# A change to a kernel

A Trainium2 kernel in raw Bass. Each change is traced through the code before it is run; then its result is given, and at the end why.

## The inputs

From the reference program:

~~~python
D_MODEL = 1024
BATCH = 1
SEQ = 1024
DEPTH = 2
HEAD_DIM = 64
N_MIXERS = 4
HEADS_PER_MIXER = D_MODEL // (N_MIXERS * HEAD_DIM)
GROUP_WIDTH = HEADS_PER_MIXER * HEAD_DIM
MIX_WIDTH = N_MIXERS * GROUP_WIDTH
BLOCK = 128
NORM_EPS = 1e-6
MLA_Q_RANK = 192
MLA_KV_RANK = 128
MLA_NOPE = 32
MLA_ROPE = 32
MLA_V = HEAD_DIM
ROPE_BASE = 10000.0
DILATED_PAIRS = ((128, 1), (512, 4), (2048, 16))
DIL_ALIGN = BLOCK * 16
SWA_WINDOW = 128
SWA_KV_HEADS = 2
SWA_GROUP = HEADS_PER_MIXER // SWA_KV_HEADS
N_GROUPS = 4
EXPERTS_PER_GROUP = 8
N_EXPERTS = N_GROUPS * EXPERTS_PER_GROUP
TOP_K = 2
D_EXPERT = 256
EXPERT_BLOCK = 128
IN_SPLITS = (MLA_Q_RANK, MLA_KV_RANK, MLA_ROPE, 3 * GROUP_WIDTH, 3 * GROUP_WIDTH, HEADS_PER_MIXER, GROUP_WIDTH, 2 * SWA_KV_HEADS * HEAD_DIM)
IN_WIDTH = sum(IN_SPLITS)
kernel_name = 'hybrid_headgroup_mla_dilated_fox_swa_hmoe'
_drawn_inputs = setup_inputs
def setup_inputs(seed: int = 0) -> dict:
    key = jax.random.key(seed)
    ks = jax.random.split(key, 20)
    def nrm(k, shape, scale):
        return jax.random.normal(k, shape, jnp.float32) * scale
    def gain(k, shape):
        return 1.0 + 0.02 * jax.random.normal(k, shape, jnp.float32)
    H = HEADS_PER_MIXER
    return {
        'x': nrm(ks[0], (BATCH, SEQ, D_MODEL), 1.0),
        'norm1_g': gain(ks[1], (DEPTH, D_MODEL)),
        'w_in': nrm(ks[2], (DEPTH, D_MODEL, IN_WIDTH), D_MODEL ** -0.5),
        'mla_gcq': gain(ks[3], (DEPTH, MLA_Q_RANK)),
        'mla_gckv': gain(ks[4], (DEPTH, MLA_KV_RANK)),
        'mla_wuq': nrm(ks[5], (DEPTH, MLA_Q_RANK, H * (MLA_NOPE + MLA_ROPE)), MLA_Q_RANK ** -0.5),
        'mla_wukv': nrm(ks[6], (DEPTH, MLA_KV_RANK, H * (MLA_NOPE + MLA_V)), MLA_KV_RANK ** -0.5),
        'qk_gq': gain(ks[7], (DEPTH, N_MIXERS, HEAD_DIM)),
        'qk_gk': gain(ks[8], (DEPTH, N_MIXERS, HEAD_DIM)),
        'fox_bf': 2.0 + 0.5 * jax.random.normal(ks[9], (DEPTH, H), jnp.float32),
        'sink': nrm(ks[10], (DEPTH, H), 0.5),
        'w_o': nrm(ks[11], (DEPTH, MIX_WIDTH, D_MODEL), 0.5 * MIX_WIDTH ** -0.5),
        'norm2_g': gain(ks[12], (DEPTH, D_MODEL)),
        'w_rg': nrm(ks[13], (DEPTH, D_MODEL, N_GROUPS), D_MODEL ** -0.5),
        'b_rg': nrm(ks[14], (DEPTH, N_GROUPS), 0.01),
        'w_re': nrm(ks[15], (DEPTH, D_MODEL, N_EXPERTS), D_MODEL ** -0.5),
        'b_re': nrm(ks[16], (DEPTH, N_EXPERTS), 0.01),
        'w1': nrm(ks[17], (DEPTH, N_EXPERTS, D_MODEL, D_EXPERT), D_MODEL ** -0.5),
        'w3': nrm(ks[18], (DEPTH, N_EXPERTS, D_MODEL, D_EXPERT), D_MODEL ** -0.5),
        'w2': nrm(ks[19], (DEPTH, N_EXPERTS, D_EXPERT, D_MODEL), D_EXPERT ** -0.5),
    }
def setup_inputs(seed=0):
    import zlib
    import numpy as np
    out = dict(_drawn_inputs(seed))
    spreads = {}
    factors = {'norm1_g': 2.763,
     'mla_gcq': 6.918,
     'mla_gckv': 5.742,
     'qk_gq': 3.596,
     'qk_gk': 4.575,
     'sink': 8.0}
    for name, (base, spread) in spreads.items():
        noise = np.random.default_rng([zlib.crc32(name.encode()), seed]).standard_normal(out[name].shape)
        drawn = base * np.exp(spread * noise) if base else spread * noise
        out[name] = jnp.asarray(drawn.astype(out[name].dtype))
    for name, factor in factors.items():
        out[name] = (out[name] * factor).astype(out[name].dtype)
    return out
~~~

## The kernel

This version passes the check below. Parts that the changes do not touch are left out, as marked.

~~~python
from contextlib import ExitStack
import concourse.bass as bass
from concourse import mybir
ALU = mybir.AluOpType
ACT = mybir.ActivationFunctionType
AX = mybir.AxisListType
F32 = mybir.dt.float32
I32 = mybir.dt.int32
U32 = mybir.dt.uint32
P = 128
EPS = 1e-6
NEG = -1e30
HD = 64
HEADS = 4
MIXERS = 4
NQR, NKV, NROPE, NNOPE = 192, 128, 32, 32
GW = HEADS * HD
CHUNKS = (352, 384, 384, 384, 388, 512)
AUG = HD + 2
# ... lines 20 to 22 left out
        self.sem, self.per_pass = sem, per_pass
    def at(self, done, k):
        return done * self.per_pass + k
def trunk(nc, ins, consts, scratch, out):
    x_in = ins["x"]
    _, SEQ, D = x_in.shape
    L = ins["w_in"].shape[0]
    NT = SEQ // P
    KT = D // P
    E = ins["w1"].shape[1]
    F = ins["w1"].shape[3]
    NG = ins["w_rg"].shape[2]
    PER = E // NG
    R = NG + E
# ... lines 37 to 45 left out
    with ctx:
        def sb(name, shape, dt=F32):
            return ctx.enter_context(nc.sbuf_tensor(name, shape, dt))
# ... lines 49 to 53 left out
        bank_pairs = [ctx.enter_context(nc.psum_tensor(f"banks{b}", [P, 1024], F32)) for b in range(4)]
        banks = [bank_pairs[b // 2][:, 512 * (b % 2):512 * (b % 2) + 512] for b in range(8)]
        ident = sb("ident", [P, P])
        ones = sb("ones", [P, P])
        w_lat = sb("w_lat", [P, 1024])
        upto = sb("upto", [P, P])
        before = sb("before", [P, P])
# ... lines 61 to 76 left out
        rs = sb("rs", [P, NT, 30])
        fg = sb("fg", [P, NT, HEADS])
        fox = sb("fox", [P, 4, NT, HEADS])
# ... lines 80 to 90 left out
        with nc.Block() as block:
            @block.sync
            def _(sp):
# ... lines 94 to 104 left out
            def _(dve):
# ... lines 106 to 118 left out
        s.NT = NT
        s.PER = PER
        s.R = R
        s.SEQ = SEQ
        s.bank_pairs = bank_pairs
        s.banks = banks
        s.base_row = base_row
        s.before = before
# ... lines 127 to 133 left out
        s.fox = fox
# ... lines 135 to 148 left out
        s.ones = ones
# ... lines 150 to 158 left out
        s.rs = rs
# ... lines 160 to 165 left out
        s.upto = upto
# ... lines 167 to 192 left out
def bcast(ap, shape):
    return ap.to_broadcast(shape)
def project_signals(s):
    sig = s.counted
    NT = s.NT
# ... lines 198 to 206 left out
    g.mm = sig("projected", 6 * NT)
# ... lines 208 to 221 left out
def project(nc, s, g, layer):
    P_, NT, KT = P, s.NT, s.KT
    D = s.D
# ... lines 225 to 238 left out
    bk = s.banks
    ins = s.ins
    def blockfn(block):
        @block.sync
        def _(sp):
# ... lines 244 to 254 left out
        def _(pe):
            def transpose_x(i, j):
                pe.wait_ge(g.x[j].sem, g.x[j].at(layer, 16 * (i + 1)))
                xs = x_t[j].rearrange("p (q k) -> p k q", k=KT)
                for k in range(KT):
                    mm = pe.transpose(bk[3 + k // 4][:, (k % 4) * P:(k % 4 + 1) * P], xs[:, k, :], s.ident[:, :])
                mm.then_inc(g.xT.sem, 1)
            def tile(i, j, last):
                t = 2 * i + j
                def chunk(c):
# ... lines 265 to 273 left out
                    for k in range(KT):
                        mm = pe.matmul(bk[b][:, 0:CHUNKS[c]], uT[j][:, k, :], w_ch[c][:, k, :],
                                       start=(k == 0), stop=(k == KT - 1))
                    mm.then_inc(g.mm.sem, 1)
# ... lines 278 to 284 left out
                for n, (a, b) in enumerate(((0, 128), (128, 192), (192, 320))):
                    mm = pe.transpose(bk[5][0:b - a, n * P:(n + 1) * P], lat[j][:, a:b], s.ident[:, :])
                mm.then_inc(g.lT.sem, 1)
# ... lines 288 to 303 left out
        def _(act):
# ... lines 305 to 315 left out
            for h in range(HEADS):
                tabs.append((s.gain_a[:, h, :], gq[0].partition_broadcast(P)))
                tabs.append((s.gain_a[:, HEADS + h, :], gk[0].partition_broadcast(P)))
# ... lines 319 to 336 left out
            def tile(i, j, last):
                t = 2 * i + j
                def evac(c):
                    n = 6 * j + c
                    b = n % 3
                    act.wait_ge(g.mm.sem, g.mm.at(layer, 6 * t + c + 1))
# ... lines 343 to 345 left out
                    elif c < 3:
                        dst = pm[1][:, t, (c - 1) * 384:c * 384]
                    elif c < 5:
# ... lines 349 to 351 left out
                    if c == 4:
                        nc.scalar.activation(s.fg[:, t, :], bk[b][:, 384:388], ACT.Copy,
                                             scale=s.rx[:, j, 2:3]).then_inc(g.mo.sem, 1)
                    nc.scalar.activation(dst, bk[b][:, 0:(384 if c == 4 else CHUNKS[c])], ACT.Copy,
# ... lines 356 to 371 left out
                for n in range(3):
                    q = 64 if n == 1 else P
                    nc.scalar.activation(latT[j][0:q, n, :], bk[5][0:q, n * P:(n + 1) * P], ACT.Copy,
# ... lines 375 to 377 left out
            nc.scalar.activation(s.junk[:, 1:2], s.eps[:, 0:1], ACT.Copy).then_inc(g.mo.sem, 3)
# ... lines 379 to 385 left out
        def _(dve):
            dve.wait_ge(g.small.sem, g.small.at(layer, g.small.per_pass))
            nc.vector.tensor_scalar(s.gain_qk[0:HD, 0:MIXERS], s.gain_raw[0:HD, 0:MIXERS], HD ** -0.5, None,
                                    ALU.mult)
# ... lines 390 to 393 left out
            def evac_x(i, j):
                t = 2 * i + j
                dve.wait_ge(g.x_rt.sem, g.x_rt.at(layer, t + 1))
                nc.vector.reciprocal(s.rx[:, j, 2:3], s.rx[:, j, 1:2]).then_inc(g.x_r.sem, 1)
                dve.wait_ge(g.xT.sem, g.xT.at(layer, t + 1))
                for half in range(2):
                    nc.vector.tensor_tensor(
                        uT[j][:, 4 * half:4 * half + 4, :], bk[3 + half][:, :].rearrange("p (k n) -> p k n", k=4),
                        bcast(s.gain1[:, 4 * half:4 * half + 4].unsqueeze(2), [P, 4, P]),
                        ALU.mult).then_inc(g.uT.sem, 1)
            def tile(i, j, last):
# ... lines 405 to 408 left out
                nc.vector.reciprocal(s.rl[:, j, 2, :], s.rl[:, j, 1, :]).then_inc(g.l_r.sem, 1)
                pa = pm[0][:, t, :]
                kva = bk[7][:, 0:384].rearrange("p (h c) -> p h c", h=HEADS)
                ka = pa[:, GW:2 * GW].rearrange("p (h c) -> p h c", h=HEADS)
                dve.wait_ge(g.am.sem, g.am.at(layer, t + 1))
                dve.wait_ge(g.l_r.sem, g.l_r.at(layer, t + 1))
                nc.vector.tensor_scalar(pa[:, 0:GW], bk[6][:, 0:GW], s.rl[:, j, 2, 0:1], None,
                                        ALU.mult).then_inc(g.ao.sem, 1)
                nc.vector.tensor_scalar(ka[:, :, 0:NNOPE], kva[:, :, 0:NNOPE], s.rl[:, j, 2, 1:2], None,
                                        ALU.mult).then_inc(g.ao.sem, 1)
                nc.vector.tensor_scalar(pa[:, 2 * GW:3 * GW].rearrange("p (h c) -> p h c", h=HEADS),
                                        kva[:, :, NNOPE:NNOPE + HD], s.rl[:, j, 2, 1:2], None,
                                        ALU.mult).then_inc(g.ao.sem, 1)
                nc.vector.tensor_tensor(ka[:, :, NNOPE:HD],
                                        bcast(lat[j][:, 320:352].unsqueeze(1), [P, HEADS, NROPE]),
                                        bcast(s.ones[:, 0:NROPE].unsqueeze(1), [P, HEADS, NROPE]),
                                        ALU.mult).then_inc(g.ao.sem, 1)
# ... lines 426 to 435 left out
        def _(pool):
            wait_alone(pool, s, g.small.sem, g.small.at(layer, g.small.per_pass))
            def tile(i, j):
# ... lines 439 to 441 left out
                qk = pm[0][:, t, 0:2 * GW]
                nc.gpsimd.tensor_tensor(sqb[:, 0:512], qk, qk, ALU.mult).then_inc(g.sq.sem, 1)
                wait_alone(pool, s, g.sq.sem, g.sq.at(layer, 4 * t + 1))
                nc.gpsimd.tensor_tensor(qk, qk, s.gain_a[:, :, :].rearrange("p h c -> p (h c)"),
                                        ALU.mult).then_inc(g.rope.sem, 1)
                hv = qk.rearrange("p (h c) -> p h c", c=HD)
                x1, x2 = hv[:, :, 32:48], hv[:, :, 48:64]
                co = bcast(s.cos_sin[:, 0, t, :].unsqueeze(1), [P, 8, 16])
                si = bcast(s.cos_sin[:, 1, t, :].unsqueeze(1), [P, 8, 16])
                wait_alone(pool, s, g.rope.sem, g.rope.at(layer, 7 * t + 1))
                for a, (u, v) in enumerate(((x1, co), (x2, si), (x2, co), (x1, si))):
                    nc.gpsimd.tensor_tensor(rot[:, a], u, v, ALU.mult).then_inc(g.rope.sem, 1)
                wait_alone(pool, s, g.rope.sem, g.rope.at(layer, 7 * t + 5))
                nc.gpsimd.tensor_tensor(x1, rot[:, 0], rot[:, 1], ALU.subtract).then_inc(g.rope.sem, 1)
                nc.gpsimd.tensor_tensor(x2, rot[:, 2], rot[:, 3], ALU.add).then_inc(g.rope.sem, 1)
                for m, reads in ((1, 3), (2, 6), (3, 7)):
                    w = 512 if m < 3 else 384
                    wait_alone(pool, s, g.mo.sem, g.mo.at(layer, 7 * t + reads + 3))
                    pq = pm[m][:, t, 0:w]
                    nc.gpsimd.tensor_tensor(sqb[:, 512 * m:512 * m + w], pq, pq, ALU.mult).then_inc(g.sq.sem, 1)
            with pool.Fori(0, NT // 2) as i:
                tile(i, 0)
                tile(i, 1)
# ... lines 465 to 488 stand in the diff
    issued, upto = [], 0
    for st in steps:
        ahead = AHEAD_WINDOW if st.window else AHEAD
        end = min(len(steps), st.i + ahead + 1)
        issued.append(list(range(upto, end)))
        upto = max(upto, end)
    return steps, issued
def qk_group(st):
    return st.k - 4 if st.pair + 1 < PAIRS and 4 <= st.k < 12 else None
def mix_half(st):
    return st.k - 2 if st.pair > 0 and st.k in (2, 3) else None
def plan_ring(steps):
    ring = [("qk", (0, q)) for q in range(8)]
    for st in steps:
        if mix_half(st) is not None:
# ... lines 504 to 510 stand in the diff
    sig = s.counted
    NT = s.NT
    steps, _ = plan_steps(NT)
    n = len(steps)
    groups = sum(len(st.blocks) for st in steps)
    g = Shared()
    g.rt = sig("head_roots_taken", 1)
    g.rsr = sig("head_scales_ready", 1)
    g.fxd = sig("fox_vector_steps", 3)
    g.fxa = sig("fox_scalar_steps", 3)
    g.fxp = sig("fox_summed", 1)
    g.fxo = sig("fox_cumulated", 2)
    g.causal = sig("causal_table_loaded", 16)
    g.bias = [sig(f"bias_table_loaded{j}", 16 * 4) for j in range(2)]
    g.wo = sig("w_o_loaded", 16)
    g.stage = sig("heads_scaled", 2 * HEADS * MIXERS + 2 * HEADS)
    g.qkt = sig("qk_transposed", 8 * PAIRS)
    g.qko = sig("qkT_ready", 8 * PAIRS)
    g.lg = sig("logits_done", n)
    g.mx = sig("logits_biased", n)
# ... lines 531 to 537 stand in the diff
    g.on = sig("heads_normalised", HEADS * MIXERS)
    g.ot = sig("mix_transposed", 2 * PAIRS)
    g.oo = sig("mixT_ready", 2 * PAIRS)
    return g
def attend(nc, s, g, layer):
    NT, SEQ = s.NT, s.SEQ
    bk, pm = s.banks, s.pm
    w = s.r_win
    steps, issued = plan_steps(NT)
    ring = plan_ring(steps)
    ring_at = {name: n for n, name in enumerate(ring)}
    kinds = [kind for kind, _ in ring]
    def cut(at, n, count):
        return [w[:, at + j * n:at + (j + 1) * n] for j in range(count)]
    qs = [a.rearrange("p (t c) -> p t c", c=AUG) for a in cut(0, 528, 2)]
    ks = [a.rearrange("p (t c) -> p t c", c=AUG) for a in cut(1056, 528, 2)]
    qT, kT = cut(2112, 1024, 4), cut(6208, 1024, 4)
    weights = w[:, 10304:13376]
    pT = cut(13376, 1024, 2)
    bias = cut(15424, 1024, 2)
    o_s = w[:, 17472:18496].rearrange("p (t c) -> p t c", c=P)
    negmax, den, sinkexp, rden = (
        w[:, 18496 + 32 * n:18528 + 32 * n].rearrange("p (a b) -> p a b", a=HEADS) for n in range(4))
# ... lines 561 to 563 left out
    neg_cum, pos_cum = s.cum[:, 1], s.cum[:, 0]
    def stages_done(pair, j):
        n = 2 * pair + j + 1
        return 2 * n + 2 * min(max(n - 2 * HEADS, 0), HEADS)
    def table(st):
        if st.window:
            return bias[st.j][:, 2 * P - st.nk:2 * P]
# ... lines 571 to 576 stand in the diff
            sp.dma_start(causal, s.consts["causal"]).then_inc(g.causal.sem, 16)
            for m in (1, 3):
                if m == 3:
                    sp.wait_ge(g.on.sem, g.on.at(layer, 2 * HEADS))
                    sp.dma_start(s.w_o, s.ins["w_o"][layer].rearrange("(k p) n -> p k n", p=P)).then_inc(g.wo.sem, 16)
                for h in range(HEADS):
                    if h >= 2 or m == 3:
                        pair = 2 * m + h // 2
                        sp.wait_ge(g.mx.sem, g.mx.at(layer, 2 * NT * pair))
                    src, n = (s.consts["dilated"][h], SEQ) if m == 1 else (s.consts["window"][h], 2 * P)
# ... lines 587 to 609 stand in the diff
                wait_alone(pe, s, g.stage.sem, g.stage.at(layer, stages_done(pair, j)))
                bank = bank_for(("qk", (pair, q)))
                for t in range(4):
                    mm = pe.transpose(bank[0:K, t * P:(t + 1) * P], (qs, ks)[a][j][:, 4 * half + t, 0:K],
                                      s.ident[:, :])
                mm.then_inc(g.qkt.sem, 1)
            def transpose_mix(pair, half):
                pe.wait_ge(g.on.sem, g.on.at(layer, 2 * pair + 2))
                bank = bank_for(("mix", (pair, half)))
                for t in range(4):
                    mm = pe.transpose(bank[:, t * P:(t + 1) * P], o_s[:, 4 * half + t, :], s.ident[:, :])
                mm.then_inc(g.ot.sem, 1)
# ... lines 622 to 657 stand in the diff
                if mix_half(st) is not None:
                    transpose_mix(st.pair - 1, mix_half(st))
                if qk_group(st) is not None:
                    transpose_heads(st.pair + 1, qk_group(st))
                transpose_weights(st)
                if st.i > 0:
                    values(steps[st.i - 1])
            values(steps[-1])
            for half in range(2):
                transpose_mix(PAIRS - 1, half)
        @block.scalar
        def _(act):
            nc.scalar.activation(s.rs[:, :, :], s.ssq[:, :, :], ACT.Sqrt, scale=1.0 / HD,
                                 bias=s.eps[:, 0:1]).then_inc(g.rt.sem, 1)
            act.wait_ge(g.fxd.sem, g.fxd.at(layer, 1))
            nc.scalar.activation(s.fox[:, 1], s.fox[:, 0], ACT.Abs).then_inc(g.fxa.sem, 1)
            act.wait_ge(g.fxa.sem, g.fxa.at(layer, 1))
            nc.scalar.activation(s.fox[:, 1], s.fox[:, 1], ACT.Exp, scale=-1.0).then_inc(g.fxa.sem, 1)
            act.wait_ge(g.fxa.sem, g.fxa.at(layer, 2))
            nc.scalar.activation(s.fox[:, 2], s.fox[:, 1], ACT.Ln, bias=s.ones[:, 0:1]).then_inc(g.fxa.sem, 1)
            def exponentials(st):
                act.wait_ge(g.ng.sem, g.ng.at(layer, st.i + 1))
# ... lines 680 to 693 stand in the diff
                if st.window and st.k >= 2 * NT - 2:
                    nc.scalar.activation(sinkexp[:, st.slot, :], negmax[:, st.slot, :], ACT.Exp,
                                         bias=s.sink_b[:, st.head:st.head + 1]).then_inc(g.sk.sem, 1)
        @block.vector
        def _(dve):
# ... lines 699 to 717 stand in the diff
                for dst, col, r in ((qs[j], HD * h, 8 * m + h), (ks[j], GW + HD * kv, 8 * m + HEADS + kv)):
                    nc.vector.tensor_tensor(dst[:, :, 0:HD], pm[m][:, :, col:col + HD],
                                            bcast(s.rs[:, :, r:r + 1], [P, NT, HD]),
                                            ALU.mult).then_inc(g.stage.sem, 1)
                if m == 2:
                    nc.vector.tensor_copy(ks[j][:, :, HD:HD + 1], neg_cum[:, :, h:h + 1]).then_inc(g.stage.sem, 1)
                    nc.vector.tensor_copy(qs[j][:, :, HD + 1:AUG], pos_cum[:, :, h:h + 1]).then_inc(
                        g.stage.sem, 1)
            def evac_heads(pair, q):
                j, a, half = q // 4, q // 2 % 2, q % 2
                m = pair // 2
                K = AUG if m == 2 else HD
# ... lines 730 to 736 stand in the diff
                    dve.wait_ge(g.bias[st.j].sem,
                                g.bias[st.j].at(layer, 16 * (st.pair % 2 + 1) + (32 if st.window else 0)))
                wait_alone(dve, s, g.lg.sem, g.lg.at(layer, st.i + 1))
                behind = [x.i for x in steps[:st.i] if x.at < st.at + st.nk and st.at < x.at + x.nk]
# ... lines 741 to 747 stand in the diff
                dve.wait_ge(g.mx.sem, g.mx.at(layer, st.i + 1))
# ... lines 749 to 765 stand in the diff
                                        ALU.mult).then_inc(g.on.sem, 1)
# ... lines 767 to 778 stand in the diff
                for i in issued[st.i]:
                    bias_and_max(steps[i])
                if st.pair + 1 < PAIRS and st.k in (2, 3):
                    scale_head(st.pair + 1, st.k - 2)
                if mix_half(st) is not None:
# ... lines 784 to 789 stand in the diff
                    normalise(st.pair - 1, 1)
# ... lines 791 to 798 stand in the diff
    with eng.Fori(1, n - 1) as i:
        body(i)
    body(n - 1)
def first(i):
    return isinstance(i, int) and i == 0
def out_signals(s):
    sig = s.counted
    NT = s.NT
    half = 16 * NT // 2
    g = Shared()
    g.wr = sig("router_weights_loaded", 32)
    g.x = [sig(f"residual_loaded{j}", half) for j in range(2)]
    g.hs = [sig(f"h_stored{j}", half) for j in range(2)]
    g.xs = [sig(f"normed_stored{j}", half) for j in range(2)]
# ... lines 813 to 816 left out
    g.rt = sig("h_root_taken", NT)
# ... lines 818 to 824 left out
def out_route(nc, s, g, layer):
    NT, KT, D, R, NG = s.NT, s.KT, s.D, s.R, s.NG
    bk, pairs, ins = s.banks, s.bank_pairs, s.ins
# ... lines 828 to 839 left out
    with nc.Block() as block:
        @block.sync
        def _(sp):
# ... lines 843 to 862 left out
        def _(pe):
            def project_tile(i, j):
                t = 2 * i + j
                pe.wait_ge(g.mt.sem, g.mt.at(layer, t + 1))
                for c in range(2):
                    for k in range(KT):
                        mm = pe.matmul(bk[2 * j + c][:, :], mt[j][:, k, :], s.w_o[:, k, 512 * c:512 * c + 512],
                                       start=(k == 0), stop=(k == KT - 1))
                mm.then_inc(g.wo.sem, 1)
            def body(i):
                for j in range(2):
# ... lines 874 to 878 left out
                    for k in range(KT):
                        mm = pe.transpose(bk[4 + k // 4][:, (k % 4) * P:(k % 4 + 1) * P], xs[:, k, :], s.ident[:, :])
                    mm.then_inc(g.xt.sem, 1)
# ... lines 882 to 884 left out
                    for k in range(KT):
                        mm = pe.matmul(bk[6][:, 0:R], xnT[j][:, k, :], w_r[:, k, :], start=(k == 0),
                                       stop=(k == KT - 1))
                    mm.then_inc(g.lm.sem, 1)
# ... lines 889 to 894 left out
        def _(act):
            def body(i):
                for j in range(2):
# ... lines 898 to 904 left out
                    nc.scalar.activation(s.rx[:, j, 1:2], s.rx[:, j, 0:1], ACT.Sqrt,
                                         bias=s.eps[:, 0:1]).then_inc(g.rt.sem, 1)
                    act.wait_ge(g.r.sem, g.r.at(layer, t + 1))
                    nc.scalar.activation(xn_t[j], h_t[j], ACT.Copy, scale=s.rx[:, j, 2:3]).then_inc(g.xn.sem, 1)
            over_pairs(act, NP, body)
        @block.vector
        def _(dve):
            def stage_mix(i, j):
                nc.vector.tensor_scalar(mt[j], mixT[:, :, bass.ds((2 * i + j) * P, P)], 1.0, None,
                                        ALU.mult).then_inc(g.mt.sem, 1)
            def body(i):
                for j in range(2):
# ... lines 917 to 924 left out
                    dve.wait_ge(g.rt.sem, g.rt.at(layer, t + 1))
                    nc.vector.reciprocal(s.rx[:, j, 2:3], s.rx[:, j, 1:2]).then_inc(g.r.sem, 1)
                    dve.wait_ge(g.xt.sem, g.xt.at(layer, t + 1))
                    for half in range(2):
                        nc.vector.tensor_tensor(
                            xnT[j][:, 4 * half:4 * half + 4, :], bk[4 + half].rearrange("p (k n) -> p k n", k=4),
                            bcast(s.gain2[:, 4 * half:4 * half + 4].unsqueeze(2), [P, 4, P]),
                            ALU.mult).then_inc(g.xo.sem, 1)
# ... lines 933 to 939 left out
    sig = s.counted
# ... lines 941 to 946 left out
def route(nc, s, g, layer):
    NT, NG, PER, E = s.NT, s.NG, s.PER, s.E
    bk, lg, t_ = s.banks, s.lg, s.r_tile
    at = [0]
# ... lines 951 to 970 left out
    steps = 16 + 16 + 28
    with nc.Block() as block:
        g.v.per_pass = ROUTE_STEPS
        @block.vector
        def _(dve):
# ... lines 976 to 987 left out
            g.dg_at = link(v.tensor_tensor(dg, gl[:, :, 0:NG], bcast(gm[:, :, 0:1], [P, NT, NG]), ALU.subtract))
            link(v.tensor_copy(gif, gi[:, :, 0:1]))
            link(v.tensor_tensor(oh, bcast(s.iota[:, 0:NG].unsqueeze(1), [P, NT, NG]),
                                 bcast(gif, [P, NT, NG]), ALU.is_equal))
            link(v.tensor_scalar(oh, oh, -1.0, BIG, ALU.add, ALU.mult))
            for t in range(NT):
                link(v.tensor_tensor(masked[:, t, :].rearrange("p (g e) -> p g e", g=NG),
                                     lg[:, t, NG:NG + E].rearrange("p (g e) -> p g e", g=NG),
                                     bcast(oh[:, t, :].unsqueeze(2), [P, NG, PER]), ALU.add))
# ... lines 997 to 1029 left out
        def _(act):
# ... lines 1031 to 1035 left out
        def _(pe):
            pe.wait_ge(g.v.sem, g.v.at(layer, g.m_at))
            pe.matmul(bk[0][:, 0:NT * E], s.before[:, :], mm_.rearrange("p t e -> p (t e)"), start=True, stop=False)
            for t in range(NT - 1):
                mm = pe.matmul(bk[0][:, (t + 1) * E:NT * E], s.ones[:, :],
                               bcast(mm_[:, t:t + 1, :], [P, NT - 1 - t, E]), start=False, stop=(t == NT - 2))
            mm.then_inc(g.p.sem, 1)
            for t in range(NT):
                mm = pe.matmul(bk[1][:, 0:E], s.ones[:, :], mm_[:, t, :], start=(t == 0), stop=(t == NT - 1))
            mm.then_inc(g.p.sem, 1)
        @block.gpsimd
        def _(pool):
# ... lines 1048 to 1055 left out
def wait_alone(eng, s, sem, value):
    reg = s.wait_value[eng.engine]
    eng.reg_mov(reg, value)
    value = eng.snap(reg)
    eng.wait_ge(s.start_sets.sem, 1)
    eng.wait_ge(sem, value)
def expert_signals(s):
    sig = s.counted
    E, NT = s.E, s.NT
# ... lines 1065 to 1068 left out
    g.w2 = [sig(f"w2_loaded{j}", 8 * E) for j in range(2)]
# ... lines 1070 to 1084 left out
    g.st = [sig(f"layer_stored{j}", 8 * NT) for j in range(2)]
    return g
def experts(nc, s, g, layer, rnd):
    NT, KT, E, F, D = s.NT, s.KT, s.E, s.F, s.D
    bk, pairs, ins = s.banks, s.bank_pairs, s.ins
    w = s.r_proj
    at = [0]
# ... lines 1092 to 1095 left out
    w2 = [a.rearrange("p (k n) -> p k n", k=F // P) for a in pair_of(F // P * D)]
# ... lines 1097 to 1101 left out
    at[0] = 0
# ... lines 1103 to 1110 left out
    def count(eng):
        return eng.snap(s.rounds_done[eng.engine])
    def next_round(eng):
        eng.reg_add(s.rounds_done[eng.engine], s.rounds_done[eng.engine], 1)
    with nc.Block() as block:
        @block.sync
        def _(sp):
            done = count(sp)
            sp.dma_start(idx, table_r[rnd]).then_inc(g.ix.sem, 16)
            def body(i):
                for j in range(2):
# ... lines 1122 to 1130 left out
                    sp.dma_start(w2[j], ins["w2"][layer, e].rearrange("(k p) n -> p k n", p=P)).then_inc(
                        g.w2[j].sem, 16)
# ... lines 1133 to 1149 left out
        def _(pool):
# ... lines 1151 to 1171 left out
        def _(pe):
            done = count(pe)
            def transpose_tokens(i, j):
                pe.wait_ge(g.gx[j].sem, g.gx[j].at(done, 16 * (i + 1)))
                xs = xg[j].rearrange("p (q k) -> p k q", k=KT)
                for k in range(KT):
                    mm = pe.transpose(bk[k // 4][:, (k % 4) * P:(k % 4 + 1) * P], xs[:, k, :], s.ident[:, :])
                mm.then_inc(g.xt.sem, 1)
            def body(i):
                for j in range(2):
# ... lines 1182 to 1186 left out
                    for k in range(KT):
                        mm = pe.matmul(bk[2 + j][:, 0:2 * F], xT[j][:, k, :], w13[j][:, k, :], start=(k == 0),
                                       stop=(k == KT - 1))
                    mm.then_inc(g.hm.sem, 1)
# ... lines 1191 to 1193 left out
                    for k in range(F // P):
                        mm = pe.transpose(bk[4][:, k * P:(k + 1) * P], hid[j][:, k * P:(k + 1) * P], s.ident[:, :])
                    mm.then_inc(g.ht.sem, 1)
                    pe.wait_ge(g.ho.sem, g.ho.at(done, e + 1))
                    pe.wait_ge(g.w2[j].sem, g.w2[j].at(done, 16 * (i + 1)))
# ... lines 1199 to 1201 left out
                    for c in range(2):
                        for k in range(F // P):
                            mm = pe.matmul(bk[6 + c][:, :], hidT[j][:, k, :], w2[j][:, k, 512 * c:512 * c + 512],
                                           start=(k == 0), stop=(k == F // P - 1))
                    mm.then_inc(g.ym.sem, 1)
# ... lines 1207 to 1210 left out
        def _(act):
            done = count(act)
            def body(i):
                for j in range(2):
# ... lines 1215 to 1218 left out
                    nc.scalar.activation(hidT[j], bk[4][:, 0:F].rearrange("p (k n) -> p k n", n=P),
                                         ACT.Copy).then_inc(g.ho.sem, 1)
# ... lines 1221 to 1223 left out
                    nc.scalar.activation(y_t[j][:, 0:512], bk[6][:, :], ACT.Copy).then_inc(g.ya.sem, 1)
# ... lines 1225 to 1230 left out
        def _(dve):
            done = count(dve)
            def evac_tokens(i, j):
                e = 2 * i + j
                dve.wait_ge(g.xt.sem, g.xt.at(done, e + 1))
                for half in range(2):
                    nc.vector.tensor_tensor(
                        xT[j][:, 4 * half:4 * half + 4, :], bk[half].rearrange("p (k n) -> p k n", k=4),
                        bcast(s.gain2[:, 4 * half:4 * half + 4].unsqueeze(2), [P, 4, P]),
                        ALU.mult).then_inc(g.xo.sem, 1)
            def body(i):
                for j in range(2):
                    e = 2 * i + j
                    dve.wait_ge(g.sl.sem, g.sl.at(done, e + 1))
                    nc.vector.tensor_tensor(hid[j], sil[j], bk[2 + j][:, F:2 * F], ALU.mult).then_inc(g.hd.sem, 1)
# ... lines 1246 to 1264 left out
            for t in range(NT):
# ... lines 1266 to 1268 left out
                for k in range(2):
                    nc.vector.scalar_tensor_tensor(out=h_t[j], in0=yg[j][k], scalar=geff[:, 2 * t + k:2 * t + k + 1],
                                                   in1=h_t[j], op0=ALU.mult, op1=ALU.add).then_inc(g.ad.sem, 1)
# ... lines 1272 to 1274 left out
def tables(seq, experts_n):
    import numpy as np
    p = np.arange(P)
    nt = seq // P
# ... lines 1279 to 1283 left out
    mult = sum(((dist >= 0) & (dist <= w) & (dist % dl == 0)).astype(np.float64)
# ... lines 1285 to 1287 left out
    window = [np.where((near >= 0) & (near < P), -sl * near, NEG) for sl in slopes[:HEADS]]
# ... lines 1289 to 1323 left out
~~~

## The check

Each version is built for the chip and then run in the instruction-level simulator with its race detector on. The run must end, and the outputs must be finite and agree with the reference within bounds. A version can fail by a data race, a semaphore race, a deadlock, NaN or inf, wrong values, a read of memory that it has not written, or a refusal by the build. The simulator fills memory that was never written with NaN and refuses most reads of bytes that still belong to an earlier tile.

## Change 1, to the kernel above

~~~diff
--- before.py
+++ after.py
@@ -465,24 +465,31 @@
     with nc.Block() as block:
         blockfn(block)
 PAIRS = MIXERS * HEADS // 2
-AHEAD, AHEAD_WINDOW = 2, 4
+AHEAD, AHEAD_WINDOW = 2, 5
+RING = 3
 def key_span(m, qb):
     k0 = max(0, qb - 1) * P if m == 3 else 0
     return k0, (qb + 1) * P - k0
+def head_at(pair, k, nt):
+    return (k + (k >= nt) + pair) % 2
 class Step:
     def __init__(self, i, nt):
         self.i = i
         self.pair, k = i // (2 * nt), i % (2 * nt)
         self.k = k
         self.m = self.pair // 2
-        self.j = k % 2
-        self.qb = k // 2 if self.j == 0 else nt - 1 - k // 2
+        self.j = head_at(self.pair, k, nt)
+        self.qb = k // 2 if (k % 2 == 0) == (k < nt) else nt - 1 - k // 2
         self.head = 2 * (self.pair % 2) + self.j
         self.slot = self.head
         self.k0, self.nk = key_span(self.m, self.qb)
         self.window = self.m == 3
-        self.bank = i % 4 if self.window else 2 * (i % 2)
-        self.at = 256 * (i % 8) if self.window else 1024 * (i % 3)
+        if self.window:
+            self.bank, self.col, self.at = i // 2 % 3, 256 * (i % 2), 256 * (i % 12)
+        elif k % 2:
+            self.bank, self.col, self.at = 0, 0, 1024 * (i // 2 % 2)
+        else:
+            self.bank, self.col, self.at = 2, 0, 2048 + 512 * (i // 2 % 2)
         self.blocks = [(c, min(512, self.nk - c)) for c in range(0, self.nk, 512)]
 def plan_steps(nt):
     steps = [Step(i, nt) for i in range(2 * nt * PAIRS)]
@@ -504,7 +511,7 @@
             ring.append(("mix", (st.pair - 1, mix_half(st))))
         if qk_group(st) is not None:
             ring.append(("qk", (st.pair + 1, qk_group(st))))
-        ring += [("w", (st.i, c)) for c, _ in st.blocks]
+        ring += [("w2" if c else "w", st.i) for c, _ in st.blocks]
     ring += [("mix", (PAIRS - 1, half)) for half in range(2)]
     return ring
 def attend_signals(s):
@@ -531,7 +538,8 @@
     g.ng = sig("negmax_ready", n)
     g.ex = sig("weights_ready", n)
     g.pt = sig("weights_transposed", groups)
-    g.po = sig("weightsT_ready", groups)
+    g.po = sig("weightsT_ready", n)
+    g.pd = sig("weightsT_second_ready", groups - n)
     g.pv = sig("values_summed", n)
     g.sk = sig("sink_terms_ready", HEADS)
     g.dn = sig("denominators_ready", HEADS * (MIXERS + 1))
@@ -571,6 +579,12 @@
         return (bias[st.j] if st.m == 1 else causal)[:, SEQ - st.nk:SEQ]
     def last_group(st):
         return sum(len(x.blocks) for x in steps[:st.i + 1])
+    def seconds(st):
+        return last_group(st) - st.i - 1
+    def ring_bank(name):
+        return 3 + ring_at[name] % RING
+    def place(st, c):
+        return st.bank + c // 512, st.col
     with nc.Block() as block:
         @block.sync
         def _(sp):
@@ -587,23 +601,13 @@
                     sp.dma_start(bias[h % 2][:, 0:n], src).then_inc(g.bias[h % 2].sem, 16)
         @block.tensor
         def _(pe):
-            pe.wait_ge(g.fxd.sem, g.fxd.at(layer, 3))
-            ls = s.fox[:, 3]
-            pe.matmul(bk[6][:, 0:NT * HEADS], s.upto[:, :], ls.rearrange("p t h -> p (t h)"),
-                      start=True, stop=False)
-            for t in range(NT - 1):
-                left = NT - 1 - t
-                mm = pe.matmul(bk[6][:, (t + 1) * HEADS:NT * HEADS], s.ones[:, :],
-                               bcast(ls[:, t:t + 1, :], [P, left, HEADS]),
-                               start=False, stop=(t == NT - 2))
-            mm.then_inc(g.fxp.sem, 1)
             def bank_for(name):
                 n = ring_at[name]
-                if n >= 2:
-                    kind = kinds[n - 2]
-                    sem = {"qk": g.qko, "w": g.po, "mix": g.oo}[kind]
-                    wait_alone(pe, s, sem.sem, sem.at(layer, kinds[:n - 1].count(kind)))
-                return bk[4 + n % 2]
+                if n >= RING:
+                    kind = kinds[n - RING]
+                    sem = {"qk": g.qko, "w": g.po, "w2": g.pd, "mix": g.oo}[kind]
+                    wait_alone(pe, s, sem.sem, sem.at(layer, kinds[:n - RING + 1].count(kind)))
+                return bk[ring_bank(name)]
             def transpose_heads(pair, q):
                 j, a, half = q // 4, q // 2 % 2, q % 2
                 K = AUG if pair // 2 == 2 else HD
@@ -622,36 +626,51 @@
             def logits(st):
                 K = AUG if st.m == 2 else HD
                 pe.wait_ge(g.qko.sem, g.qko.at(layer, 8 * st.pair + 4 * st.j + 4))
-                used = {st.bank + c // 512 for c, _ in st.blocks}
-                before = [x.i for x in steps[:st.i] if used & {x.bank + c // 512 for c, _ in x.blocks}]
+                used = {place(st, c) for c, _ in st.blocks}
+                if st.window and st.i - 6 < 2 * NT * 6:
+                    used = {(bank, 256 * n) for bank, _ in used for n in range(2)}
+                before = [x.i for x in steps[:st.i] if used & {place(x, c) for c, _ in x.blocks}]
                 if before:
                     pe.wait_ge(g.mx.sem, g.mx.at(layer, before[-1] + 1))
                 q = 2 * (st.pair % 2) + st.j
                 for c, cw in st.blocks:
-                    mm = pe.matmul(bk[st.bank + c // 512][:, 0:cw], qT[q][0:K, st.qb * P:(st.qb + 1) * P],
+                    bank, col = place(st, c)
+                    mm = pe.matmul(bk[bank][:, col:col + cw], qT[q][0:K, st.qb * P:(st.qb + 1) * P],
                                    kT[q][0:K, st.k0 + c:st.k0 + c + cw], start=True, stop=True)
                 mm.then_inc(g.lg.sem, 1)
             def transpose_weights(st):
                 pe.wait_ge(g.ex.sem, g.ex.at(layer, st.i + 1))
                 for c, cw in st.blocks:
-                    bank = bank_for(("w", (st.i, c)))
+                    bank = bank_for(("w2" if c else "w", st.i))
                     for b in range(0, cw, P):
                         at = st.at + c + b
                         mm = pe.transpose(bank[:, b:b + P], weights[:, at:at + P], s.ident[:, :])
                     mm.then_inc(g.pt.sem, 1)
             def values(st):
-                pe.wait_ge(g.po.sem, g.po.at(layer, last_group(st)))
+                pe.wait_ge(g.po.sem, g.po.at(layer, st.i + 1))
                 if st.pair > 0 and st.k < 2:
-                    pe.wait_ge(g.on.sem, g.on.at(layer, 2 * st.pair - 1 + st.j))
+                    pe.wait_ge(g.on.sem, g.on.at(layer, 2 * st.pair - 1 + st.k))
                 v0 = 384 + HD * (st.head // 2) if st.window else 2 * GW + HD * st.head
                 for b in range(0, st.nk, P):
+                    if b == 512:
+                        pe.wait_ge(g.pd.sem, g.pd.at(layer, seconds(st)))
                     mm = pe.matmul(bk[6 + st.j][:, st.qb * HD:(st.qb + 1) * HD], pT[st.i % 2][:, b:b + P],
                                    pm[st.m][:, (st.k0 + b) // P, v0:v0 + HD], start=(b == 0),
                                    stop=(b == st.nk - P))
                 mm.then_inc(g.pv.sem, 1)
-            pe.wait_ge(g.fxo.sem, g.fxo.at(layer, 2))
             for q in range(8):
                 transpose_heads(0, q)
+            pe.wait_ge(g.fxd.sem, g.fxd.at(layer, 3))
+            ls = s.fox[:, 3]
+            pe.matmul(bk[6][:, 0:NT * HEADS], s.upto[:, :], ls.rearrange("p t h -> p (t h)"),
+                      start=True, stop=False)
+            for t in range(NT - 1):
+                left = NT - 1 - t
+                mm = pe.matmul(bk[6][:, (t + 1) * HEADS:NT * HEADS], s.ones[:, :],
+                               bcast(ls[:, t:t + 1, :], [P, left, HEADS]),
+                               start=False, stop=(t == NT - 2))
+            mm.then_inc(g.fxp.sem, 1)
+            pe.wait_ge(g.fxo.sem, g.fxo.at(layer, 2))
             for st in steps:
                 for i in issued[st.i]:
                     logits(steps[i])
@@ -680,14 +699,13 @@
                 x = weights[:, st.at:st.at + st.nk]
                 nc.scalar.activation(x, x, ACT.Exp, bias=negmax[:, st.slot, st.qb:st.qb + 1],
                                      accum_out=den[:, st.slot, st.qb:st.qb + 1]).then_inc(g.ex.sem, 1)
+            for i in issued[0]:
+                exponentials(steps[i])
             for st in steps:
-                for n, (c, cw) in enumerate(st.blocks):
-                    if st.i == 0:
-                        for i in issued[0]:
-                            exponentials(steps[i])
-                    act.wait_ge(g.pt.sem, g.pt.at(layer, last_group(st) - len(st.blocks) + n + 1))
-                    nc.scalar.activation(pT[st.i % 2][:, c:c + cw], bk[4 + ring_at[("w", (st.i, c))] % 2][:, 0:cw],
-                                         ACT.Copy).then_inc(g.po.sem, 1)
+                n = st.blocks[0][1]
+                act.wait_ge(g.pt.sem, g.pt.at(layer, last_group(st) - len(st.blocks) + 1))
+                nc.scalar.activation(pT[st.i % 2][:, 0:n], bk[ring_bank(("w", st.i))][:, 0:n],
+                                     ACT.Copy).then_inc(g.po.sem, 1)
                 if st.i > 0:
                     for i in issued[st.i]:
                         exponentials(steps[i])
@@ -699,19 +717,8 @@
             for j in range(2):
                 nc.vector.memset(qs[j][:, :, HD:HD + 1], 1.0)
                 nc.vector.memset(ks[j][:, :, HD + 1:HD + 2], 1.0)
-            dve.wait_ge(g.rt.sem, g.rt.at(layer, 1))
-            nc.vector.reciprocal(s.rs[:, :, :], s.rs[:, :, :]).then_inc(g.rsr.sem, 1)
             nc.vector.tensor_tensor(s.fox[:, 0], s.fg[:, :, :], bcast(s.fox_b[:, :].unsqueeze(1), [P, NT, HEADS]),
                                     ALU.add).then_inc(g.fxd.sem, 1)
-            dve.wait_ge(g.fxa.sem, g.fxa.at(layer, 3))
-            dve.wait_ge(g.fxd.sem, g.fxd.at(layer, 1))
-            nc.vector.tensor_scalar(s.fox[:, 3], s.fox[:, 0], 0.0, None, ALU.min).then_inc(g.fxd.sem, 1)
-            dve.wait_ge(g.fxd.sem, g.fxd.at(layer, 2))
-            nc.vector.tensor_tensor(s.fox[:, 3], s.fox[:, 3], s.fox[:, 2], ALU.subtract).then_inc(g.fxd.sem, 1)
-            dve.wait_ge(g.fxp.sem, g.fxp.at(layer, 1))
-            flat = bk[6][:, 0:NT * HEADS].rearrange("p (t h) -> p t h", h=HEADS)
-            nc.vector.tensor_copy(pos_cum, flat).then_inc(g.fxo.sem, 1)
-            nc.vector.tensor_scalar(neg_cum, flat, -1.0, None, ALU.mult).then_inc(g.fxo.sem, 1)
             def scale_head(pair, j):
                 m, h = pair // 2, 2 * (pair % 2) + j
                 kv = pair % 2 if m == 3 else h
@@ -730,7 +737,7 @@
                 dve.wait_ge(g.qkt.sem, g.qkt.at(layer, 8 * pair + q + 1))
                 nc.vector.tensor_scalar(
                     (qT, kT)[a][2 * (pair % 2) + j][0:K, 512 * half:512 * half + 512],
-                    bk[4 + ring_at[("qk", (pair, q))] % 2][0:K, :],
+                    bk[ring_bank(("qk", (pair, q)))][0:K, :],
                     s.gain_qk[0:K, MIXERS * a + m:MIXERS * a + m + 1], None, ALU.mult).then_inc(g.qko.sem, 1)
             def bias_and_max(st):
                 if st.k < 2 and st.m in (1, 3):
@@ -741,7 +748,8 @@
                 ahead_of = [x for x in range(len(steps)) if st.i in issued[x]][0]
                 if behind and behind[-1] >= ahead_of:
                     wait_alone(dve, s, g.pt.sem, g.pt.at(layer, last_group(steps[behind[-1]])))
-                banks = s.bank_pairs[st.bank // 2][:, 512 * (st.bank % 2):512 * (st.bank % 2) + st.nk]
+                col = 512 * (st.bank % 2) + st.col
+                banks = s.bank_pairs[st.bank // 2][:, col:col + st.nk]
                 nc.vector.tensor_tensor_reduce(out=weights[:, st.at:st.at + st.nk], in0=banks, in1=table(st),
                                                scale=1.0, scalar=-3e38, op0=ALU.add, op1=ALU.max,
                                                accum_out=s.rowmax[:, st.i % 2:st.i % 2 + 1]).then_inc(g.mx.sem, 1)
@@ -749,17 +757,23 @@
                 floor = s.sink_b[:, st.head:st.head + 1] if st.window else s.never[:, 0:1]
                 nc.vector.tensor_scalar(negmax[:, st.slot, st.qb:st.qb + 1], s.rowmax[:, st.i % 2:st.i % 2 + 1],
                                         floor, -1.0, ALU.max, ALU.mult).then_inc(g.ng.sem, 1)
-            def normalise(pair, j):
+            def second_group(st):
+                c, cw = st.blocks[1]
+                dve.wait_ge(g.pt.sem, g.pt.at(layer, last_group(st)))
+                nc.vector.tensor_copy(pT[st.i % 2][:, c:c + cw],
+                                      bk[ring_bank(("w2", st.i))][:, 0:cw]).then_inc(g.pd.sem, 1)
+            def normalise(pair, turn):
+                j = head_at(pair, 2 * NT - 2 + turn, NT)
                 m, h = pair // 2, 2 * (pair % 2) + j
                 slot = h
-                dve.wait_ge(g.pv.sem, g.pv.at(layer, 2 * NT * (pair + 1) - 1 + j))
+                dve.wait_ge(g.pv.sem, g.pv.at(layer, 2 * NT * (pair + 1) - 1 + turn))
                 if m == 3:
-                    dve.wait_ge(g.sk.sem, g.sk.at(layer, h + 1))
+                    dve.wait_ge(g.sk.sem, g.sk.at(layer, 2 * (pair % 2) + turn + 1))
                     nc.vector.tensor_tensor(den[:, slot, :], den[:, slot, :], sinkexp[:, slot, :],
                                             ALU.add).then_inc(g.dn.sem, 1)
-                    dve.wait_ge(g.dn.sem, g.dn.at(layer, dn_done(pair, j) - 1))
+                    dve.wait_ge(g.dn.sem, g.dn.at(layer, dn_done(pair, turn) - 1))
                 nc.vector.reciprocal(rden[:, slot, :], den[:, slot, :]).then_inc(g.dn.sem, 1)
-                dve.wait_ge(g.dn.sem, g.dn.at(layer, dn_done(pair, j)))
+                dve.wait_ge(g.dn.sem, g.dn.at(layer, dn_done(pair, turn)))
                 nc.vector.tensor_tensor(o_s[:, :, HD * j:HD * (j + 1)],
                                         bk[6 + j][:, :].rearrange("p (t c) -> p t c", c=HD),
                                         bcast(rden[:, slot, :].unsqueeze(2), [P, NT, HD]),
@@ -767,12 +781,23 @@
             def evac_mix(pair, half):
                 dve.wait_ge(g.ot.sem, g.ot.at(layer, 2 * pair + half + 1))
                 nc.vector.tensor_copy(mixT[:, pair, 512 * half:512 * half + 512],
-                                      bk[4 + ring_at[("mix", (pair, half))] % 2]).then_inc(g.oo.sem, 1)
+                                      bk[ring_bank(("mix", (pair, half)))]).then_inc(g.oo.sem, 1)
+            dve.wait_ge(g.rt.sem, g.rt.at(layer, 1))
+            nc.vector.reciprocal(s.rs[:, :, :], s.rs[:, :, :]).then_inc(g.rsr.sem, 1)
             dve.wait_ge(g.rsr.sem, g.rsr.at(layer, 1))
             scale_head(0, 0)
             scale_head(0, 1)
             for q in range(8):
                 evac_heads(0, q)
+            dve.wait_ge(g.fxa.sem, g.fxa.at(layer, 3))
+            dve.wait_ge(g.fxd.sem, g.fxd.at(layer, 1))
+            nc.vector.tensor_scalar(s.fox[:, 3], s.fox[:, 0], 0.0, None, ALU.min).then_inc(g.fxd.sem, 1)
+            dve.wait_ge(g.fxd.sem, g.fxd.at(layer, 2))
+            nc.vector.tensor_tensor(s.fox[:, 3], s.fox[:, 3], s.fox[:, 2], ALU.subtract).then_inc(g.fxd.sem, 1)
+            dve.wait_ge(g.fxp.sem, g.fxp.at(layer, 1))
+            flat = bk[6][:, 0:NT * HEADS].rearrange("p (t h) -> p t h", h=HEADS)
+            nc.vector.tensor_copy(pos_cum, flat).then_inc(g.fxo.sem, 1)
+            nc.vector.tensor_scalar(neg_cum, flat, -1.0, None, ALU.mult).then_inc(g.fxo.sem, 1)
             dve.wait_ge(g.causal.sem, g.causal.at(layer, 16))
             dve.wait_ge(g.fxo.sem, g.fxo.at(layer, 2))
             for st in steps:
@@ -784,6 +809,8 @@
                     evac_mix(st.pair - 1, mix_half(st))
                 if qk_group(st) is not None:
                     evac_heads(st.pair + 1, qk_group(st))
+                if len(st.blocks) > 1:
+                    second_group(st)
                 if st.k == 2 * NT - 1:
                     normalise(st.pair, 0)
                 if st.pair > 0 and st.k == 0:
@@ -791,8 +818,8 @@
             normalise(PAIRS - 1, 1)
             for half in range(2):
                 evac_mix(PAIRS - 1, half)
-def dn_done(pair, j):
-    n = 2 * pair + j + 1
+def dn_done(pair, turn):
+    n = 2 * pair + turn + 1
     return n + max(n - 3 * HEADS, 0)
 def over_pairs(eng, n, body):
     body(0)
~~~

### Trace

1. The hunks, in order (SEQ 1024, so NT = 8, 16 steps per pair, 128 steps):
- `AHEAD_WINDOW` goes 4 to 5, and `RING = 3` is new. `head_at` picks the head. `Step` gets new `j`, `qb`, `bank`, `col` and `at`.
- `plan_ring` names the second weight group `"w2"`.
- `g.po` counts n, and the new `g.pd` counts groups - n.
- `seconds`, `ring_bank` (banks 3 to 5) and `place` are new.
- PE: the fox sum moves after `transpose_heads(0, q)`. `bank_for` looks back 3 entries. `logits` works by (bank, col), and `values` waits on `po` and then `pd`.
- ACT evacuates the first group only.
- DVE: the fox steps move later, `second_group` is new, and `normalise` and `dn_done` go by turn.

2. Coverage of `qb` and `j`. In pair 0, k = 0,2,4,6 gives j 0 with qb 0..3, and k = 1,3,5,7 gives j 1 with qb 7..4. At k = 8,10,12,14, j is 1 with qb 3..0, and at k = 9,11,13,15, j is 0 with qb 4..7. Each head gets all eight blocks. Odd pairs swap the heads. Coverage closes.

3. Weight slots and PSUM outside the window. Even k has nk <= 512, one block, bank 2, `at` 2048 or 2560. Odd k has nk 640 to 1024, two blocks, banks 0 and 1, `at` 0 or 1024. The end is 2560 + 512 = 3072, exactly the width of `w[:, 10304:13376]`. Window slots end at 256 * 11 + 256 = 3072. Logits use banks 0 to 2, the ring 3 to 5 and values 6 and 7, so these sets are disjoint.

4. Does the fox move make a cycle? DVE issues the add (`fxd` 1) first. ACT then reaches `fxa` 3 after its root. DVE does the root reciprocal, the two `scale_head` calls and eight `evac_heads`, and PE's eight transposes match them. DVE raises `fxd` to 2 and 3, PE waits for 3 and raises `fxp`, and DVE raises `fxo` to 2. PE waits `fxo` 2 before the first `values` writes bank 6. `neg_cum` and `pos_cum` are read only by pair 4's `scale_head`, later on the same engine and after the `fxo` wait. No cycle is found here.

5. Ring counts. `bank_for` at n >= 3 waits for entry n - 3 of its kind, counting `kinds[:n - 2]`, which includes that entry. `po` goes up once per step and `pd` once per two-block step. `values` waits `po` = i + 1 and, at b == 512, `pd` = `seconds(st)`. For step 1, `last_group` is 3 and 3 - 1 - 1 = 1, which agrees. The ring's release counts close.

6. Normalise turns. At k = 15 turn 0 uses `head_at(pair, 14)`, whose `pv` count is 16 * (pair + 1) - 1. Turn 1 uses k = 15's head. The next pair's k = 0 head equals `head_at(pair, 14)`: for pair 0 that is (14 + 1) % 2 = 1, and for pair 1 at k = 0 it is also 1. So `on` = 2 * pair - 1 + k protects the right bank. Sink counts follow k = 14 and k = 15 in the same turn order. This is consistent.

7. Window logits share a bank. Steps 102 and 103 both take bank 51 % 3 = 0, at columns 0 and 256. Step 103 is outside the widened set (103 - 6 = 97, not below 96), so `before` ends at 97 and PE waits only for `mx` of 97. DVE may still be reading step 102 in columns 0 to 255 of that bank through `tensor_tensor_reduce`. The Trainium skill's PSUM page says a TensorE write and a VectorE access to one bank and quadrant collide even at disjoint columns. Between `logits(102)` and `logits(103)` PE waits for `ex` of 97 and `po` of 97, neither of which waits for `mx` of 102. The overlap is therefore possible, but it depends on timing.

8. Does the longer lookahead reach a head before its qT and kT exist? In `plan_steps` with `ahead` 5, step 106 has end 112 and step 107 has end 113, so `issued[107]` is [112]. Step 107 is pair 6, k = 11. Step 112 is pair 7, k = 0.

The new head for step 112 is `head_at(7, 0, 8)` = (0 + 0 + 7) % 2 = 1, so j is 1 at the pair's first step. `logits(112)` runs

`pe.wait_ge(g.qko.sem, g.qko.at(layer, 8 * st.pair + 4 * st.j + 4))`

with 56 + 4 + 4 = 64, meaning all eight groups of pair 7.

9. Who raises `qko` to 64? `qk_group` gives `st.k - 4` for k in 4..11, so k = 11 gives q = 7. PE's order inside a step is `for i in issued[st.i]: logits(steps[i])`, then the mix, then `transpose_heads(st.pair + 1, qk_group(st))`. At step 107 the transpose of (7, 7) therefore stands behind `logits(112)` on PE.

Transposes already issued: 8 for pair 0 before the loop, 48 for pairs 1 to 6, and q = 0..6 of pair 7, which makes 63. `evac_heads(7, 7)` waits `qkt` = 8 * 7 + 7 + 1 = 64, so `qko` stays at or below 63 in that pass.

DVE at step 107 is also behind `bias_and_max(steps[112])`, which waits for `lg` 113. That increment belongs to the very matmul PE has not started. ACT cannot break this either, because it increments neither `qkt` nor `qko`.

10. Could an earlier pass or another path supply the missing count? `g.qkt` and `g.qko` have 8 * PAIRS = 64 per pass, and `at` adds `done * per_pass`. In layer 0 the target is 64 flat and only 63 increments can precede it. Nothing in the printed lines adds another.

11. Do the other pair starts hit this? With `AHEAD` 2, a pair's first step is issued at k = 14 of the pair before, after q = 7 at k = 11. Pair 6's step 96 is issued at step 94 and needs only j = 0. With the old values (j = 0, ahead 4), step 112 was issued at k = 12 and needed 60, already reached. Only the new parity and the lookahead of 5 together make the wait circular, at the entry to pair 7.

12. Weighing. The shared bank of step 7 is met a few steps earlier in program order, but it needs DVE's read and PE's write to overlap. The circular wait at step 107 in layer 0 is met on every schedule: PE waits for `qko` 64, and the transpose that leads to it is later in PE's own queue. The forecast is a deadlock, with the bank collision as the less certain alternative.

Verdict before the run: it deadlocks (chance of passing: 2 in 100).

### Result

The version failed with a data race.

~~~text
PsumBankConflict: PSUM bank conflict (core 0): DVE READ(banks0) and the earlier PE WRITE(banks0) both use PSUM bank 0, partitions 0-31, and nothing orders them: the earlier instruction is PE instruction #1788 and engine DVE is only synchronized with PE instructions through #1784.
Prior Instruction I-5231 :  PE Matmult wait:S[logits_biased]>=R[PE_tmp_5214] out=[dt.float32@banks0_set+256:[[1024, 128], [1, 256]]] in=[dt.float32@r_win_set+7616:[[19232, 64], [1, 256]], dt.float32@r_win_set+3648:[[19232, 64], [1, 128]]] start_tensor_calc=True stop_tensor_calc=True tile_size=(64, 128) tile_position=(0, 0)  update:S[logits_done]++1
Current Instruction I-8580 : DVE TENSOR_TENSOR_REDUCE_ADD_MAX wait:S[logits_done]>=R[DVE_DVE_wait_value_snap_8576] out=[dt.float32@r_win_set+11840:[[19232, 128], [1, 256]], dt.float32@rowmax_set:[[2, 128], [1, 1]]] in=[dt.float32@banks0_set:[[1024, 128], [1, 256]], dt.float32@r_win_set+15424:[[19232, 128], [1, 256]], -300000000000000000000000000000000000000, 1] isa_opcode=174 verify=True op_name=TENSOR_TENSOR_REDUCE_ADD_MAX rd1_en=True subdim=0 shape=CustomDveShape.TTSS imm2=0.0 row=1 perf_max=0 stateful=False 
~~~

## Trying a fix

Step 7 found it: PE #1788 is `logits(103)`, at `banks0` plus 256, and DVE reads step 102 (weights 11840, `at` 1536). Every window step must wait for its bank's previous reader. Steps 8 and 9 hold too; `qk_group` one step earlier mends them and keeps the lookahead.

~~~diff
--- before.py
+++ after.py
@@ -502,5 +502,5 @@
     return steps, issued
 def qk_group(st):
-    return st.k - 4 if st.pair + 1 < PAIRS and 4 <= st.k < 12 else None
+    return st.k - 3 if st.pair + 1 < PAIRS and 3 <= st.k < 11 else None
 def mix_half(st):
     return st.k - 2 if st.pair > 0 and st.k in (2, 3) else None
@@ -628,5 +628,5 @@
                 pe.wait_ge(g.qko.sem, g.qko.at(layer, 8 * st.pair + 4 * st.j + 4))
                 used = {place(st, c) for c, _ in st.blocks}
-                if st.window and st.i - 6 < 2 * NT * 6:
+                if st.window:
                     used = {(bank, 256 * n) for bank, _ in used for n in range(2)}
                 before = [x.i for x in steps[:st.i] if used & {place(x, c) for c, _ in x.blocks}]
~~~

Step 103 now waits for `mx` of 102, which DVE reaches at step 97 while PE stands at 98. Group (7, 7) moves to step 106, ahead of `logits(112)`. Group 0 falls at k = 3, after its head is scaled at k = 2. There the ring takes mix, qk, w and w2, in the same order on PE and DVE, so its counts still close. A hidden fault elsewhere in the large change is the main risk. Chance of passing: 83 in 100.

The patched version passed the check.

The run confirms that the two hunks together pass, though the patched version was not run on a chip. It does not prove the `qk_group` hunk alone. The patch cures the race and gives up filling one half of a window bank while DVE reads the other. The columns and the lookahead of 5 stay. "There the ring takes mix, qk, w and w2" fails for pair 0, which has no mix, and pair 6, which has no w2. The w entries are also evacuated by ACT, so only mix, qk and w2 have an order on DVE to match.

## Why change 1 failed

The Trainium skill's PSUM page sets the unit at bank and quadrant: a TensorE write and a VectorE read there collide at disjoint columns too, with an error and mostly wrong data for the reader. Before the change `i % 4` and a set of whole banks kept them apart. The second rule is that PE's queue is in order, so a wait cannot be fed by a transpose behind it.

The trace in hindsight. Step 7 found the exact pair but called it something that "depends on timing", and step 12 ranked it below the deadlock because it needs the two accesses to overlap. That was the unchecked assumption: the check runs a race detector, and a missing wait is enough for it. The position also decided it. `logits(103)` is issued at step 98 and `logits(112)` only at step 107.

Step 7 also lists the waits loosely. Between `logits(102)` and `logits(103)`, `transpose_weights(97)` waits for an `ex` count of 98 and `values(96)` for a `po` count of 97, which is step 96's evacuation. It leaves out the `on` count of 11 that `values(96)` also waits for, which DVE reaches at its step 95, before it reads step 102. The `mx` count of 101 that `logits(101)` waits for comes before `logits(102)` and covers only steps up to 100, so the finding stands.

Step 4 is wrong that `neg_cum` and `pos_cum` are read only by pair 4's `scale_head`. Pair 5 also has m 2 and reads them, for heads 2 and 3. That read is later still on the same engine, so the step's conclusion stands.

The deadlock of steps 8 to 11 recounts correctly (`qko` 64 needed, 63 possible), but no run reached it. The patched version lacks it: group (7, 7) is transposed at step 106, before `logits(112)` at step 107.

To carry over. When a change packs two tiles into one PSUM bank by columns, order each TensorE write against every other engine's access to that bank and quadrant, whichever comes first and whichever columns they use. When ranking faults, place an access that no wait orders by where it comes in the program, since this race detector needs no overlap in time.
